# A change to a kernel

A Trainium2 kernel in raw Bass. Each change is traced through the code before it is run; then its result is given, and at the end why.

## The inputs

From the reference program:

~~~python
D_MODEL = 1024
BATCH = 1
SEQ = 2048
DEPTH = 2
GRID_W = 64
CTX_LEN = 256
N_EVEN = (DEPTH + 1) // 2
N_ODD = DEPTH // 2
EPS = 1e-6
GLA_HEADS = 4
GLA_DK = 64
GLA_DV = 128
GLA_GATE_RANK = 16
GLA_TAU = 16.0
GLA_CHUNK = 64
MLA_HEADS = 4
MLA_Q_RANK = 256
MLA_KV_RANK = 128
MLA_NOPE = 128
MLA_ROPE = 64
MLA_V = 128
ROPE_BASE = 10000.0
Q_BLOCK = 128
FOURIER_GROUPS = 4
FOURIER_GW = D_MODEL // FOURIER_GROUPS
D_FF = 2816
N_EXPERTS = 8
TOP_K = 2
D_FF_EXPERT = 3584
IN_SPLITS = (GLA_HEADS * GLA_DK, GLA_HEADS * GLA_DK, GLA_HEADS * GLA_DV, GLA_GATE_RANK, GLA_GATE_RANK,
             GLA_HEADS * GLA_DV, MLA_Q_RANK, MLA_KV_RANK, MLA_ROPE)
D_IN = (2 * GLA_HEADS * GLA_DK + 2 * GLA_HEADS * GLA_DV + 2 * GLA_GATE_RANK
        + MLA_Q_RANK + MLA_KV_RANK + MLA_ROPE)
MIX_WIDTH = GLA_HEADS * GLA_DV + MLA_HEADS * MLA_V
kernel_name = "hybrid_gla_mla_fnet_moe_dit"
~~~

The reference program's inputs, by name, type and shape:

~~~text
x: float32 [1, 2048, 1024]
c: float32 [1, 1024]
ctx: float32 [1, 256, 1024]
c_ctx: float32 [1024]
w_mod: float32 [2, 1024, 6144]
b_mod: float32 [2, 6144]
g_mix_pre: float32 [2, 1024]
g_mix_post: float32 [2, 1024]
g_ffn_pre: float32 [2, 1024]
g_ffn_post: float32 [2, 1024]
e_w_in: float32 [1, 1024, 2016]
e_w_gate_f: float32 [1, 16, 256]
e_b_gate_f: float32 [1, 256]
e_w_gate_b: float32 [1, 16, 256]
e_b_gate_b: float32 [1, 256]
e_gla_norm: float32 [1, 128]
e_q_norm: float32 [1, 256]
e_w_uq: float32 [1, 256, 768]
e_kv_norm: float32 [1, 128]
e_w_ukv: float32 [1, 128, 1024]
e_w_o: float32 [1, 1024, 1024]
e_w1: float32 [1, 1024, 2816]
e_w3: float32 [1, 1024, 2816]
e_w2: float32 [1, 2816, 1024]
o_w_o: float32 [1, 1024, 1024]
o_w_router: float32 [1, 1024, 8]
o_w1: float32 [1, 8, 1024, 3584]
o_w3: float32 [1, 8, 1024, 3584]
o_w2: float32 [1, 8, 3584, 1024]
~~~

## The kernel

This version passes the check below. Parts that the changes do not touch are left out, as marked.

~~~python
from contextlib import ExitStack
import numpy as np
import concourse.bass as bass
from concourse import mybir
F32 = mybir.dt.float32
U32 = mybir.dt.uint32
I32 = mybir.dt.int32
ALU = mybir.AluOpType
ACT = mybir.ActivationFunctionType
AXX = mybir.AxisListType.X
P = 128
BANK = 512
# ... lines 13 to 16 left out
NT = SEQ // P
NC = CTX // P
NA = NT + NC
EPS = 1e-6
HEADS = 4
DK, DV = 64, 128
RANK = 16
QR, KVR, ROPE, NOPE = 256, 128, 64, 128
D_IN = 2016
COL_Q, COL_K, COL_V, COL_Z, COL_R, COL_CQ, COL_CKV, COL_KR = 0, 256, 512, 1024, 1056, 1568, 1824, 1952
GRID_W = 64
class Memory:
    def __init__(self, nc, ctx, name):
        self.nc, self.ctx, self.name = nc, ctx, name
        self.numbers = []
        ctx.callback(self.zero)
    def zero(self):
        self.numbers.sort()
        while self.numbers:
            first = self.numbers.pop(0)
            end = first + 1
            while self.numbers and self.numbers[0] == end:
                end += 1
                self.numbers.pop(0)
            self.nc.all_engine_barrier(sems_to_clear=range(first, end))
    def sbuf(self, name, shape, dt=F32):
        return self.ctx.enter_context(self.nc.sbuf_tensor(f"{self.name}_{name}", shape, dt))
    def psum(self, name, shape, dt=F32):
        return self.ctx.enter_context(self.nc.psum_tensor(f"{self.name}_{name}", shape, dt))
    def sem(self, name):
        handle = self.ctx.enter_context(self.nc.semaphore(f"{self.name}_{name}"))
        self.numbers.append(handle.num)
        return handle
    def software_sem(self, name):
        return self.nc.alloc_semaphore(f"{self.name}_{name}")
def rows(ap, t):
    return ap.rearrange("(t p) n -> t p n", p=P)[bass.ds(t, 1)].rearrange("a p n -> p (a n)")
def enter(nc, cc, w_mod, b_mod, g_mix_pre, g_ffn_pre, g_mix_post, g_ffn_post, src, w, dst, ident_d, cols_d, gate_d):
    NB = 4
    blocks = [(b * BANK, min(D_IN, (b + 1) * BANK)) for b in range(NB)]
    WIDE = 4 * BANK
    RING = 5
# ... lines 59 to 66 left out
        W = m.sbuf("w", [P, KD, D_IN])
        X = m.sbuf("x", [P, 2, D])
# ... lines 69 to 78 left out
        ident = m.sbuf("ident", [P, P])
# ... lines 80 to 87 left out
        stat = m.sbuf("stat", [P, 2, 4])
        eps = m.sbuf("eps", [P, 1])
        psM = m.psum("psM", [P, BANK])
        psX = m.psum("psX", [P, BANK])
        psT = m.psum("psT", [P, 2, BANK])
        psO = m.psum("psO", [P, NB, BANK])
        small_in, post_in, zeroed, consts_set = (m.sem(n) for n in ("small_in", "post_in", "zeroed", "consts_set"))
        w_in = [m.sem(f"w_in{b}") for b in range(NB)]
        x_in = [m.sem(f"x_in{s}") for s in range(2)]
        c_in = [m.sem(f"c_in{s}") for s in range(RING)]
        b_in = [m.sem(f"b_in{s}") for s in range(2)]
# ... lines 99 to 101 left out
        squared, rooted, inverted, xn_done, tr_done = (m.sem(n) for n in ("squared", "rooted", "inverted", "xn_done", "tr_done"))
# ... lines 103 to 105 left out
        block = ctx.enter_context(nc.Block())
# ... lines 107 to 159 left out
        def _(pool):
            pool.memset(SIL[:, :, :], 0.0).then_inc(zeroed, 1)
            pool.memset(O[:, :, 0:COL_K], 0.0)
            pool.memset(O[:, :, COL_R:COL_CKV], 0.0).then_inc(o_cleared, 1)
            for n in range(NA):
                pool.wait_ge(banks_a, 2 * n + 2)
                pool.wait_ge(banks_v, 2 * n + 2)
                pool.dma_start(rows(dst, n), O[:, n % 2]).then_inc(o_stored[n % 2], 16)
            for s in range(2):
                pool.wait_ge(o_stored[s], 16 * (NA // 2))
# ... lines 170 to 377 left out
def dense(nc, mix_d, w_o, x0_d, gate0, cols, w1, w3, w2, gate1, x1_d, x2_d, ident_d, HX, clear):
    F = w1.shape[2]
    FW = 2 * P
    FC = F // FW
    NB = SEQ // BANK
    TB = BANK // P
    HB = BANK // 2
    HK = KD // 2
    N = FC * NB
    RING = 3
# ... lines 388 to 393 left out
    with ExitStack() as ctx:
        m = Memory(nc, ctx, "de")
        BIG = m.sbuf("big", [P, NT, D])
# ... lines 397 to 399 left out
        G = m.sbuf("g", [P, D])
        ZERO = m.sbuf("zero", [P, D])
        ident = m.sbuf("ident", [P, P])
        mod = m.sbuf("mod", [P, 2, KD])
        stat = m.sbuf("stat", [P, 2, 6, NT])
        eps = m.sbuf("eps", [P, 1])
# ... lines 406 to 416 left out
        junk = BIG[:, 15]
# ... lines 418 to 420 left out
        const_in, ident_in, g1_in, eps_set = (m.sem(n) for n in ("const_in", "ident_in", "g1_in", "eps_set"))
# ... lines 422 to 438 left out
        block = ctx.enter_context(nc.Block())
# ... lines 440 to 636 left out
        def _(act):
# ... lines 638 to 643 left out
            def norm_o(n):
# ... lines 645 to 647 left out
                nc.scalar.activation(XN[n % 2].rearrange("p (h n) -> p h n", h=2), PS[:, o_bank(n):o_bank(n) + 2], ACT.Square,
                                     accum_out=stat[:, 0, 0, n:n + 1]).then_inc(sq_o, 1)
# ... lines 650 to 720 left out
        def _(dve):
# ... lines 722 to 760 left out
            def combine(u):
# ... lines 762 to 775 left out
                nc.vector.tensor_tensor(T[:, 2], PS[:, 3, 0:HB], T[:, 1], ALU.add).then_inc(comb, 1)
# ... lines 777 to 783 left out
                nc.vector.tensor_tensor(T[:, 1], PS[:, 1 - u % 2, 0:HB], T[:, 1], ALU.add).then_inc(comb, 1)
                nc.vector.tensor_tensor(T[:, 3], PS[:, 1 - u % 2, 0:HB], T[:, 2], ALU.add).then_inc(comb, 1)
# ... lines 786 to 790 left out
                nc.vector.tensor_tensor(T[:, 1], PS[:, 2, 0:HB], T[:, 1], ALU.add).then_inc(comb, 1)
# ... lines 792 to 795 left out
                nc.vector.tensor_tensor(T[:, 2], T[:, 2], PS[:, 3, 0:HB], ALU.subtract).then_inc(comb, 1)
# ... lines 797 to 811 left out
            def add_x(t):
                dve.wait_ge(root_y, t + 1)
                nc.vector.reciprocal(stat[:, 1, 2, t:t + 1], stat[:, 1, 1, t:t + 1]).then_inc(inv_y, 1)
                dve.wait_ge(inv_y, t + 1)
                nc.vector.scalar_tensor_tensor(YA[:, t], YA[:, t], stat[:, 1, 2, t:t + 1], G[:, :], ALU.mult, ALU.mult).then_inc(scaled, 1)
# ... lines 817 to 819 left out
            def norm_x(t):
                dve.wait_ge(root_x, t + 1)
                nc.vector.reciprocal(stat[:, 1, 5, t:t + 1], stat[:, 1, 4, t:t + 1]).then_inc(inv_x, 1)
# ... lines 823 to 859 left out
        def _(pool):
# ... lines 861 to 877 left out
            for u in range(2 * N):
                weight_sums(u)
                for t in range(2 * u, min(2 * u + 2, n_clear)):
# ... lines 881 to 997 stand in the diff
    groups = [(g, min(KT, g + 4)) for g in range(0, KT, 4)]
    NCH, NG = len(chunks), len(groups)
    SCALE = float(NOPE + ROPE) ** -0.5
    NB = SEQ // BANK
# ... lines 1002 to 1014 stand in the diff
        WQ = m.sbuf("wq", [P, 2, HEADS, KVR])
        WV = m.sbuf("wv", [P, HEADS, DV])
        ident = m.sbuf("ident", [P, P])
        QPA = m.sbuf("qpa", [P, HEADS, SEQ])
        QRA = m.sbuf("qra", [P, HEADS, SEQ])
# ... lines 1020 to 1036 stand in the diff
        qp_done, qp_out = m.sem("qp_done"), m.sem("qp_out")
        s_done = m.sem("s_done")
        c_max = m.sem("c_max")
# ... lines 1040 to 1045 left out
        t_out = m.sem("t_out")
        pv_done = m.sem("pv_done")
# ... lines 1048 to 1054 stand in the diff
        block = ctx.enter_context(nc.Block())
# ... lines 1056 to 1091 stand in the diff
        def _(pool):
# ... lines 1093 to 1099 stand in the diff
                nc.gpsimd.tensor_tensor(BT[:, s, 2], B22, B12, ALU.subtract).then_inc(bt_made, 1)
                pool.wait_ge(bt_made, 4 * i + 1)
                nc.gpsimd.tensor_tensor(BT[:, s, 1], B22, BT[:, s, 0], ALU.subtract).then_inc(bt_made, 1)
                pool.wait_ge(bt_made, 4 * i + 3)
# ... lines 1104 to 1122 stand in the diff
                b, h = n // HEADS, n % HEADS
# ... lines 1124 to 1140 stand in the diff
                if u:
                    pe.wait_ge(exp_done, (u - 1) * NCH + c + 1)
                nc.tensor.matmul(ps[:, c, 0:z - a], QPA[:, h, t * P:(t + 1) * P], ckvT[:, a:z], start=True, stop=False)
            def rotary(u, c):
                t, h = u // HEADS, u % HEADS
                a, z = chunks[c]
                half = slice(c % 2 * ROPE, (c % 2 + 1) * ROPE)
                nc.tensor.matmul(ps[:, c, 0:z - a], QRA[half, h, t * P:(t + 1) * P], krT[half, a:z], start=False, stop=True).then_inc(s_done, 1)
            def turn(u, j):
# ... lines 1150 to 1155 left out
                for q in range(a, z):
                    last = nc.tensor.transpose(ps[:, 5 + k % 2, (q - a) * P:(q - a + 1) * P], PM[:, u % 2, q * P:(q + 1) * P], ident[:, :])
# ... lines 1158 to 1179 left out
            pe.wait_ge(qp_out, NB * HEADS)
            pe.wait_ge(qr_both, 32 * NROPE)
            for u in range(NU + 4):
# ... lines 1183 to 1195 left out
                for j in range(2, NG):
                    if 1 <= u <= NU:
                        turn(u - 1, j)
# ... lines 1199 to 1211 stand in the diff
                    return
                act.wait_ge(pv_done, p + 1)
# ... lines 1214 to 1224 stand in the diff
                if u < NU:
                    s = u % 2
                    act.wait_ge(neg_max, u + 1)
                    for c, (a, z) in enumerate(chunks):
                        nc.scalar.activation(PM[:, s, a:z], ps[:, c, 0:z - a], ACT.Exp, bias=top[:, s, 1:2], scale=SCALE,
# ... lines 1230 to 1245 stand in the diff
                dve.wait_ge(t_done, u * NG + j + 1)
                if j == 0 and u % 2 == 0 and p >= 2:
                    dve.wait_ge(pv_done, p - 1)
                nc.vector.tensor_copy(PT[:, p % 2, a:z, u % 2], ps[:, 5 + (u * NG + j) % 2, 0:(z - a) * P].rearrange("p (k n) -> p k n", n=P)).then_inc(t_out, 1)
            def invert(u):
# ... lines 1251 to 1254 left out
                nc.vector.reciprocal(INV[:, u:u + 1], top[:, s, 2:3]).then_inc(inv_done, 1)
# ... lines 1256 to 1273 left out
def gla(nc, proj_d, w_gate, b_gate, cum_d, rest_d, mask_d, ident_d, g, mix_d):
    C = P // 2
    QK = HEADS * DK
    W = HEADS * DV
# ... lines 1278 to 1287 left out
    with ExitStack() as ctx:
        m = Memory(nc, ctx, "gl")
        X = m.sbuf("x", [P, 2, 2 * QK])
# ... lines 1291 to 1294 left out
        LA = m.sbuf("la", [P, 2, GT, 2 * QK])
# ... lines 1296 to 1303 left out
        S = m.sbuf("s", [P, 2 * NA, HEADS, DV])
        O = m.sbuf("o", [P, NT, W])
# ... lines 1306 to 1308 left out
        ident = m.sbuf("ident", [P, P])
        one = m.sbuf("one", [P, 1])
        eps = m.sbuf("eps", [P, 1])
        G = m.sbuf("g", [P, W])
        stat = m.sbuf("stat", [P, 3, NT, HEADS])
# ... lines 1314 to 1316 left out
        psT = m.psum("psT", [P, 2, BANK])
        psS = m.psum("psS", [P, 2, BANK])
        first_in, const_in, gates_in, mask_in, gain_in = (m.sem(n) for n in ("first_in", "const_in", "gates_in", "mask_in", "gain_in"))
        wg_zeroed, zeroed, ones_set = (m.sem(n) for n in ("wg_zeroed", "zeroed", "ones_set"))
        x_in = [m.sem(f"x_in{s}") for s in range(2)]
# ... lines 1322 to 1329 left out
        outer_done, summed, squared, silu = (m.sem(n) for n in ("outer_done", "summed", "squared", "silu"))
        rooted, inverted, gained, mixed, stored = (m.sem(n) for n in ("rooted", "inverted", "gained", "mixed", "stored"))
        block = ctx.enter_context(nc.Block())
        NR = 2 * GT
        R = LA[:, :, :, :].rearrange("p a t n -> p (a t) n")
# ... lines 1335 to 1338 left out
        def _(sp):
            sp.dma_start(ident[:, :], ident_d).then_inc(first_in, 16)
            sp.dma_start(ZA[:, :, :], proj_d[:, COL_Z:COL_R].rearrange("(t p) n -> p t n", p=P)).then_inc(first_in, 16)
# ... lines 1342 to 1374 left out
        def _(pe):
# ... lines 1376 to 1472 left out
            for i, t in enumerate(backward):
                ps = psS if i % 2 else psT
# ... lines 1475 to 1502 left out
            def take(t):
                act.wait_ge(ds_done, t + 1)
                b = slot_b(2 * t)
                nc.scalar.activation(S[0:C, 2 * t:2 * t + 2].rearrange("p c h v -> p c (h v)"), psS[0:C, :], ACT.Copy)
                nc.scalar.activation(S[C:P, b:b + 2].rearrange("p c h v -> p c (h v)"), psS[C:P, :], ACT.Copy).then_inc(ds_out, 1)
# ... lines 1508 to 1642 left out
        def _(pool):
            pool.memset(WG[:, :, :, :], 0.0).then_inc(wg_zeroed, 1)
            pool.memset(AF[:, :, :], 0.0)
            pool.memset(AB[:, :, :], 0.0).then_inc(zeroed, 1)
            for t in range(NA):
                pool.wait_ge(x_in[t % 2], 16 * (t // 2 + 1))
                pool.wait_ge(exp_done, t + 1)
                for d in range(2):
                    k = X[:, t % 2, QK:2 * QK].rearrange("p (h k) -> p h k", k=DK)
                    en = EN[:, :].rearrange("p (h d k) -> p d h k", h=HEADS, d=2)[:, d]
                    last = pool.tensor_tensor(en, k, en, ALU.mult)
                last.then_inc(k_scaled, 1)
                for d in range(2):
                    k = X[:, t % 2, QK:2 * QK].rearrange("p (h k) -> p h k", k=DK)
                    er = ER[:, t % 2, 1].rearrange("p (h d k) -> p d h k", h=HEADS, d=2)[:, d]
                    last = pool.tensor_tensor(er, k, er, ALU.mult)
                last.then_inc(kh_done, 1)
# ... lines 1660 to 1665 left out
def fourier(nc, HX, tw1_d, tw2_d, dft_d, alt_d, wa_d, wb_d, x_d, order_d, gate, cols_mix, cols, w_router, iota_d, tri_d, ones_d, rows_d, level_d, x_out, xs_d,
# ... lines 1667 to 1672 left out
    TILES = [(b, t) for b, n in enumerate(BLOCKS) for t in range(n // P)]
# ... lines 1674 to 1688 left out
        G = m.sbuf("g", [P, D])
        ident = m.sbuf("ident", [P, P])
# ... lines 1691 to 1694 left out
        stat = m.sbuf("stat", [P, 6, NT])
        eps = m.sbuf("eps", [P, 1])
# ... lines 1697 to 1721 left out
        psT = m.psum("psT", [P, 2, BANK])
# ... lines 1723 to 1725 left out
        X = [HX[:, 12 + i] for i in range(4)]
        HT = [HX[:, 2 + i].rearrange("p (k n) -> p k n", k=KD) for i in range(2)]
        junk = HX[:, 4]
        WB = AT[:, :, :].rearrange("p (g h) n -> p g (h n)", h=2)
        PRE = RUN[:, len(SHIFTS) % 2, PAD:PAD + SEGS]
        w_in, const_in, tw2_in, set_up = (m.sem(n) for n in ("w_in", "const_in", "tw2_in", "set_up"))
# ... lines 1732 to 1737 left out
        x_in = [m.software_sem(f"x_in{s}") for s in range(4)]
        sq_y, root_y, inv_y, scaled, summed = (m.sem(n) for n in ("sq_y", "root_y", "inv_y", "scaled", "summed"))
        sq_x, root_x, inv_x, normed, tr_done, ht_a, ht_v = (m.sem(n) for n in ("sq_x", "root_x", "inv_x", "normed", "tr_done", "ht_a", "ht_v"))
# ... lines 1741 to 1745 left out
        block = ctx.enter_context(nc.Block())
# ... lines 1747 to 1967 left out
            def take(ch, at, n_rows, bank):
                act.wait_ge(f_done, seen[0] + 1)
                seen[0] += 1
                nc.scalar.activation(PQ[:, ch, :, at:at + n_rows], psA[:, bank % 2, 0:2 * n_rows].rearrange("p (c n) -> p c n", c=2),
                                     ACT.Copy, scale=modm[:, 1, ch:ch + 1]).then_inc(f_out, 1)
# ... lines 1973 to 2240 left out
NE = 8
# ... lines 2242 to 2265 left out
def finish(nc, ys_d, POS, GK, x_d, order_d, gate, out):
    DEPTH = 6
# ... lines 2268 to 2270 left out
        X = m.sbuf("x", [P, DEPTH, D])
        junk = m.sbuf("junk", [P, D])
        G = m.sbuf("g", [P, D])
        ORD = m.sbuf("ord", [P, NT], U32)
        stat = m.sbuf("stat", [P, 3, NT])
        eps = m.sbuf("eps", [P, 1])
        const_in, order_in, eps_set = m.sem("const_in"), m.sem("order_in"), m.sem("eps_set")
        y_in = [m.software_sem(f"y_in{s}") for s in range(DEPTH)]
        x_in = [m.sem(f"x_in{s}") for s in range(DEPTH)]
        stored = [m.software_sem(f"stored{s}") for s in range(DEPTH)]
        first, mixed, squared, rooted, inverted, scaled, summed = (
            m.sem(n) for n in ("first", "mixed", "squared", "rooted", "inverted", "scaled", "summed"))
        block = ctx.enter_context(nc.Block())
        @block.sync
        def _(sp):
            sp.dma_start(ORD[:, :], order_d).then_inc(order_in, 16)
            sp.dma_start(G[:, :], gate.rearrange("(a n) -> a n", a=1).to_broadcast([P, D])).then_inc(const_in, 16)
            for t in range(NT):
                if t >= DEPTH:
                    sp.wait_ge(stored[t % DEPTH], 16 * (t // DEPTH))
                sp.dma_start(X[:, t % DEPTH], rows(x_d, t)).then_inc(x_in[t % DEPTH], 16)
        @block.gpsimd
        def _(pool):
            def gather(t):
                if t >= DEPTH:
                    pool.wait_ge(summed, t - DEPTH + 1)
                for k in range(2):
                    pool.indirect_dma_start(out=Y[:, t % DEPTH, k], out_offset=None, in_=ys_d,
                                            in_offset=bass.IndirectOffsetOnAxis(ap=POS[:, k, t:t + 1], axis=0)).then_inc(y_in[t % DEPTH], 16)
            for t in range(DEPTH):
                gather(t)
            pool.wait_ge(order_in, 16)
            for t in range(NT):
                pool.wait_ge(summed, t + 1)
                pool.indirect_dma_start(out=out, out_offset=bass.IndirectOffsetOnAxis(ap=ORD[:, t:t + 1], axis=0),
                                        in_=X[:, t % DEPTH], in_offset=None).then_inc(stored[t % DEPTH], 16)
                if t + DEPTH < NT:
                    gather(t + DEPTH)
            for s in range(DEPTH):
                pool.wait_ge(stored[s], 16 * len(range(s, NT, DEPTH)))
        @block.scalar
        def _(act):
            act.wait_ge(eps_set, 1)
            def weigh(t):
                act.wait_ge(y_in[t % DEPTH], 32 * (t // DEPTH + 1))
                nc.scalar.activation(Y[:, t % DEPTH, 0], Y[:, t % DEPTH, 0], ACT.Copy, scale=GK[:, 0, t:t + 1]).then_inc(first, 1)
            weigh(0)
            for t in range(NT):
                if t + 1 < NT:
                    weigh(t + 1)
                act.wait_ge(mixed, t + 1)
                nc.scalar.activation(junk[:, :], Y[:, t % DEPTH, 1], ACT.Square, accum_out=stat[:, 0, t:t + 1]).then_inc(squared, 1)
                act.wait_ge(squared, t + 1)
                nc.scalar.activation(stat[:, 1, t:t + 1], stat[:, 0, t:t + 1], ACT.Sqrt, bias=eps[:, 0:1], scale=1.0 / D).then_inc(rooted, 1)
# ... lines 2325 to 2344 left out
def experts(nc, xs_d, cols, ident_d, w1, w3, w2, wt, CT, GG, GK, ys_d):
    F = w1.shape[2]
    FW = 2 * P
    FC = F // FW
    HK = KD // 2
    HM = max(HALVES)
    TILES = -(-2 * HM // P)
# ... lines 2352 to 2354 left out
    with ExitStack() as ctx:
# ... lines 2356 to 2358 left out
        X = m.sbuf("x", [P, TILES, D])
        ident = m.sbuf("ident", [P, P])
# ... lines 2361 to 2373 left out
        const_in, share, share_made = (m.sem(n) for n in ("const_in", "share", "share_made"))
        passed_sp, passed_pool, passed_act, passed_pe, passed_dve = (m.sem(n) for n in ("passed_sp", "passed_pool", "passed_act", "passed_pe", "passed_dve"))
        w1_in, w3_in, w2_in = ([m.sem(f"{n}{s}") for s in range(2)] for n in ("w1_in", "w3_in", "w2_in"))
        x_in, tr_done, half_a, half_v, t_made = (m.sem(n) for n in ("x_in", "tr_done", "half_a", "half_v", "t_made"))
# ... lines 2378 to 2386 left out
        block = ctx.enter_context(nc.Block())
# ... lines 2388 to 2418 left out
            def load_x(j):
                row = listed(sp, 0, j, ROWS_END)
                for t in range(TILES):
                    sp.dma_start(X[:, t], xs_d[bass.ds(sp.snap((row + t * P).with_bounds(min_val=0, max_val=ROWS_END + t * P)), P), :]).then_inc(x_in, 16)
# ... lines 2423 to 2681 left out
        def _(act):
            act.wait_ge(const_in, 32)
            def take(x, j, at):
                t, bank = x // 2, x if isinstance(j, int) else 7
                act.wait_ge(tr_done, x + 1 if isinstance(j, int) else j * (2 * TILES) + x + 1)
                for k in range(4, 8):
                    out = XT[:, at if isinstance(at, slice) else bass.ds(at, 1), k, t * P:(t + 1) * P].rearrange("p a n -> p (a n)")
                    last = nc.scalar.activation(out, PS[:, bank, (k - 4) * P:(k - 3) * P], ACT.Identity,
                                                bias=mod[:, 0, k:k + 1], scale=mod[:, 1, k:k + 1])
                last.then_inc(half_a, 1)
# ... lines 2692 to 2730 left out
        def _(dve):
# ... lines 2732 to 2739 left out
            def take(x, j, at):
                t, bank = x // 2, x if isinstance(j, int) else 7
                dve.wait_ge(tr_done, x + 1 if isinstance(j, int) else j * (2 * TILES) + x + 1)
                for k in range(4):
                    out = XT[:, at if isinstance(at, slice) else bass.ds(at, 1), k, t * P:(t + 1) * P].rearrange("p a n -> p (a n)")
                    last = nc.vector.tensor_scalar(out, PS[:, bank, k * P:(k + 1) * P], mod[:, 1, k:k + 1], mod[:, 0, k:k + 1], ALU.mult, ALU.add)
                last.then_inc(half_v, 1)
            def sum_parts(j, at, step):
                early = isinstance(j, int)
# ... lines 2749 to 2793 left out
            for t, h in enumerate(HALVES):
                n, ahead = sized(dve, t)
                parts = outs(h)
# ... lines 2797 to 2886 left out
def build(nc, a, out):
    def scratch(name, shape):
        return nc.dram_tensor(name, shape, F32).ap()
    cols = scratch("cols", [2, 2, P, 2, 2, KD])
    gate = scratch("gate", [2, 2, D])
    proj = scratch("proj", [NA * P, D_IN])
    mix = scratch("mix", [SEQ, D])
# ... lines 2894 to 2896 left out
    xs, ys = scratch("xs", [(NE * NT + SPARE) * P, D]), scratch("ys", [(NE * NT + SPARE) * P, D])
    wt = nc.dram_tensor("wt", [NE, a["o_w2"].shape[1] // (2 * P), P, 4, BANK], F32).ap()
    ident = a["ident"]
    enter(nc, a["cc"], a["w_mod"], a["b_mod"], a["g_mix_pre"], a["g_ffn_pre"], a["g_mix_post"], a["g_ffn_post"], a["xall"], a["e_w_in"], proj,
# ... lines 2901 to 2912 stand in the diff
        CT, GG = m.sbuf("ct", [1, 4, LIST], I32), m.sbuf("gg", [P, 3, NT])
        RI = m.sbuf("ri", [1, LIST + SEGS])
        with ExitStack() as inner:
            HX = Memory(nc, inner, "hx").sbuf("h", [P, NT, D])
            dense(nc, mix, a["e_w_o"], x[0], gate[0, 0], cols[0, 1, :, 0], a["e_w1"], a["e_w3"], a["e_w2"], gate[0, 1], x[1], x[2], ident, HX,
                  (xs, ys))
            fourier(nc, HX, a["tw1"], a["tw2"], a["dft"], a["alt"], a["w_fold_a"], a["w_fold_b"], x[2], a["order"], gate[1, 0],
                    cols[1, 0, :, 0], cols[1, 1, :, 0], a["o_w_router"], a["iota8"], a["tri"], a["ones"], a["rows"], a["level"], x[3], xs,
                    POS, CT, RI, GG, ident)
        experts(nc, xs, cols[1, 1, :, 0], ident, a["o_w1"], a["o_w3"], a["o_w2"], wt, CT, GG, GK, ys)
        finish(nc, ys, POS, GK, x[3], a["order"], gate[1, 1], x[4])
def constants():
    f = np.float32
    c = {"ident": np.eye(P, dtype=f), "iota8": np.arange(8, dtype=f)[None], "ones": np.ones((P, P), f),
         "tri": np.triu(np.ones((P, P), f), 1), }
    first = [e * SEQ for e in range(NE)] + [NE * SEQ]
    c["rows"] = np.concatenate([np.arange(LIST), np.array([first] * NS).reshape(-1)]).astype(f)[None]
# ... lines 2930 to 2941 left out
    tok = np.arange(SEQ)
# ... lines 2943 to 2946 left out
    S = np.concatenate([-sin[:, :q], sin[:, :q], -sin[:, q:], sin[:, q:]], 1).astype(f)
# ... lines 2948 to 2951 left out
    for d, upto, after in (("f", j <= i, j > i), ("b", j >= i, j < i)):
# ... lines 2953 to 3018 left out
~~~

## The check

Each version is built for the chip and then run in the instruction-level simulator with its race detector on. The run must end, and the outputs must be finite and agree with the reference within bounds. A version can fail by a data race, a semaphore race, a deadlock, NaN or inf, wrong values, a read of memory that it has not written, or a refusal by the build. The simulator fills memory that was never written with NaN and refuses most reads of bytes that still belong to an earlier tile.

## Change 1, to the kernel above

~~~diff
--- before.py
+++ after.py
@@ -881,117 +881,11 @@
                     for c in clear:
                         pool.dma_start(rows(c, t), ZERO[:, :]).then_inc(cleared, 16)
             pool.wait_ge(cleared, 16 * n_clear * len(clear))
-def mla_prepare(nc, proj_d, q_norm, kv_norm, rope_tok, ident_d, ckvT, krT, ckv, cqT):
-    W = D_IN - COL_CQ
+def mla(nc, proj_d, q_norm, kv_norm, rope_tok, w_uqT, w_uq_rope, w_ukT, w_ukv, rope_feat, ident_d, mix_d, w2_d, wt_d):
+    WX = D_IN - COL_CQ
     KV, KR = COL_CKV - COL_CQ, COL_KR - COL_CQ
-    RING = 4
-    with ExitStack() as ctx:
-        m = Memory(nc, ctx, "mp")
-        X = m.sbuf("x", [P, RING, W])
-        RT = m.sbuf("rt", [P, NA, 2, ROPE])
-        N = m.sbuf("n", [P, 2, QR])
-        R = m.sbuf("r", [P, 2, 2, ROPE])
-        RD = m.sbuf("rd", [P, 2, 2, ROPE])
-        junk = m.sbuf("junk", [P, QR])
-        junk2 = m.sbuf("junk2", [P, KVR])
-        G = m.sbuf("g", [P, KVR])
-        qn = m.sbuf("qn", [P, 2])
-        ident = m.sbuf("ident", [P, P])
-        stat = m.sbuf("stat", [P, NA, 6])
-        eps = m.sbuf("eps", [P, 1])
-        psT = m.psum("psT", [P, 2, BANK])
-        psK = m.psum("psK", [P, 2, BANK])
-        psR = m.psum("psR", [P, 2, BANK])
-        const_in, rt_in, eps_set = m.sem("const_in"), m.sem("rt_in"), m.sem("eps_set")
-        x_in = [m.sem(f"x_in{s}") for s in range(RING)]
-        squared, rooted, inverted, parts = (m.sem(n) for n in ("squared", "rooted", "inverted", "parts"))
-        ready, tr_done, out_a, out_v = (m.sem(n) for n in ("ready", "tr_done", "out_a", "out_v"))
-        block = ctx.enter_context(nc.Block())
-        @block.sync
-        def _(sp):
-            def load(n):
-                if n >= RING:
-                    sp.wait_ge(ready, n - RING + 1)
-                    sp.wait_ge(squared, 2 * (n - RING + 1))
-                sp.dma_start(X[:, n % RING], rows(proj_d[:, COL_CQ:D_IN], n)).then_inc(x_in[n % RING], 16)
-            load(0)
-            sp.dma_start(ident[:, :], ident_d).then_inc(const_in, 16)
-            sp.dma_start(G[:, :], kv_norm.to_broadcast([P, KVR])).then_inc(const_in, 16)
-            sp.dma_start(qn[:, :], q_norm).then_inc(const_in, 16)
-            load(1)
-            sp.dma_start(RT[:, :], rope_tok.rearrange("(t p) a n -> p t a n", p=P)).then_inc(rt_in, 16)
-            for n in range(2, NA):
-                load(n)
-        @block.scalar
-        def _(act):
-            act.wait_ge(const_in, 48)
-            act.wait_ge(eps_set, 1)
-            def square(n):
-                x = X[:, n % RING]
-                act.wait_ge(x_in[n % RING], 16 * (n // RING + 1))
-                nc.scalar.activation(junk[:, 0:QR], x[:, 0:QR], ACT.Square, accum_out=stat[:, n, 0:1]).then_inc(squared, 1)
-                nc.scalar.activation(junk2[:, :], x[:, KV:KV + KVR], ACT.Square, accum_out=stat[:, n, 1:2]).then_inc(squared, 1)
-                act.wait_ge(squared, n * 2 + 2)
-                nc.scalar.activation(stat[:, n, 2:3], stat[:, n, 0:1], ACT.Sqrt, bias=eps[:, 0:1], scale=1.0 / QR)
-                nc.scalar.activation(stat[:, n, 3:4], stat[:, n, 1:2], ACT.Sqrt, bias=eps[:, 0:1], scale=1.0 / KVR).then_inc(rooted, 1)
-            def take(n):
-                act.wait_ge(tr_done, n + 1)
-                for k in range(2):
-                    nc.scalar.activation(cqT[:, k, n * P:(n + 1) * P], psT[:, n % 2, k * P:(k + 1) * P], ACT.Copy, scale=qn[:, k:k + 1])
-                nc.scalar.activation(krT[:, n * P:(n + 1) * P], psR[:, n % 2, 0:P], ACT.Copy).then_inc(out_a, 1)
-            square(0)
-            square(1)
-            for n in range(NA):
-                if n + 2 < NA:
-                    square(n + 2)
-                take(n)
-        @block.vector
-        def _(dve):
-            nc.vector.memset(eps[:, :], EPS).then_inc(eps_set, 1)
-            dve.wait_ge(const_in, 48)
-            def normalise(n):
-                s = n % 2
-                x = X[:, n % RING]
-                dve.wait_ge(rooted, n + 1)
-                nc.vector.reciprocal(stat[:, n, 4:6], stat[:, n, 2:4]).then_inc(inverted, 1)
-                if n == 0:
-                    dve.wait_ge(rt_in, 16)
-                if n >= 2:
-                    dve.wait_ge(tr_done, n - 1)
-                kr = x[:, KR:KR + ROPE].rearrange("p (a u n) -> p a u n", a=2, u=2)
-                sn = RT[:, n, 1].rearrange("p (a u n) -> p a u n", a=2, u=2)
-                r1 = R[:, s, 1].rearrange("p (a u n) -> p a u n", a=2, u=2)
-                nc.vector.tensor_tensor(R[:, s, 0], x[:, KR:KR + ROPE], RT[:, n, 0], ALU.mult)
-                nc.vector.tensor_tensor(r1[:, :, 0], kr[:, :, 1], sn[:, :, 0], ALU.mult)
-                nc.vector.tensor_tensor(r1[:, :, 1], kr[:, :, 0], sn[:, :, 1], ALU.mult).then_inc(parts, 1)
-                dve.wait_ge(inverted, n + 1)
-                nc.vector.tensor_scalar(N[:, s], x[:, 0:QR], stat[:, n, 4:5], None, ALU.mult)
-                nc.vector.scalar_tensor_tensor(ckv[:, n], x[:, KV:KV + KVR], stat[:, n, 5:6], G[:, :], ALU.mult, ALU.mult)
-                dve.wait_ge(parts, n + 1)
-                nc.vector.tensor_tensor(RD[:, s], R[:, s, 0:1].to_broadcast([P, 2, ROPE]), R[:, s, 1:2].to_broadcast([P, 2, ROPE]),
-                                        ALU.add).then_inc(ready, 1)
-            def take(n):
-                dve.wait_ge(tr_done, n + 1)
-                nc.vector.tensor_copy(ckvT[:, n * P:(n + 1) * P], psK[:, n % 2, 0:P]).then_inc(out_v, 1)
-            normalise(0)
-            for n in range(NA):
-                if n + 1 < NA:
-                    normalise(n + 1)
-                take(n)
-        @block.tensor
-        def _(pe):
-            pe.wait_ge(const_in, 48)
-            for n in range(NA):
-                s = n % 2
-                pe.wait_ge(ready, n + 1)
-                if n >= 2:
-                    pe.wait_ge(out_a, n - 1)
-                    pe.wait_ge(out_v, n - 1)
-                for k in range(2):
-                    nc.tensor.transpose(psT[:, s, k * P:(k + 1) * P], N[:, s, k * P:(k + 1) * P], ident[:, :])
-                nc.tensor.transpose(psK[:, s, 0:P], ckv[:, n], ident[:, :])
-                nc.tensor.transpose(psR[:, s, 0:P], RD[:, s].rearrange("p a n -> p (a n)"), ident[:, :]).then_inc(tr_done, 1)
-def mla_attend(nc, w_uqT, w_uq_rope, w_ukT, w_ukv, rope_feat, ident_d, ckvT, krT, ckv, cqT, mix_d, w2_d, wt_d):
+    XR = 4
+    AHEAD = NC + 4
     KT = NA
     KEYS = KT * P
     chunks = [(c * BANK, min(KEYS, (c + 1) * BANK)) for c in range((KEYS + BANK - 1) // BANK)]
@@ -1002,13 +896,20 @@
     NU = NT * HEADS
     NP = NU // 2
     HALF = KT // 2
-    RING = 3
-    HB = BANK // 2
+    RING = 2
     FC = w2_d.shape[1] // (2 * P)
-    PIECES = NE * FC * 2
+    PIECES = NE * FC
     PER_T = PIECES // NT
     with ExitStack() as ctx:
         m = Memory(nc, ctx, "ma")
+        ckvT, krT, ckv = m.sbuf("ckvT", [P, NA * P]), m.sbuf("krT", [P, NA * P]), m.sbuf("ckv", [P, NA, P])
+        cqT = m.sbuf("cqT", [P, 2, NA * P])
+        R = m.sbuf("r", [P, 2, 2, ROPE])
+        RD = m.sbuf("rd", [P, 2, 2, ROPE])
+        G = m.sbuf("g", [P, KVR])
+        qn = m.sbuf("qn", [P, 2])
+        norms = m.sbuf("norms", [P, NA, 6])
+        eps = m.sbuf("eps", [P, 1])
         WUT = m.sbuf("wut", [P, HEADS, QR])
         WUR = m.sbuf("wur", [P, 2, 2, HEADS * ROPE])
         WKT = m.sbuf("wkt", [P, HEADS, KVR])
@@ -1020,17 +921,27 @@
         PM = m.sbuf("pm", [P, 2, KEYS])
         PT = m.sbuf("pt", [P, 2, KT, 2, P])
         OL = m.sbuf("ol", [P, 2, P])
-        MX = m.sbuf("mx", [P, HEADS * DV])
+        MX = m.sbuf("mx", [P, 2, HEADS * DV])
         stat = m.sbuf("stat", [P, 2, 2, 8])
         top = m.sbuf("top", [P, 2, 4])
         INV = m.sbuf("inv", [P, NU])
-        BR = m.sbuf("br", [P, RING, 2, 2, HB])
-        BT = m.sbuf("bt", [P, RING, 4, HB])
+        BT = m.sbuf("bt", [P, RING, 4, BANK])
         ps = m.psum("ps", [P, 8, BANK])
         RF = PT[:, 0].rearrange("p k h n -> p (k h n)")[:, 0:2 * SEQ].rearrange("p (a n) -> p a n", a=2)
         QC = PM[:, 0, 0:2 * BANK].rearrange("p (s n) -> p s n", s=2)
         QS = PM[:, 1, 0:2 * BANK].rearrange("p (s n) -> p s n", s=2)
+        BR = cqT[:, :, :].rearrange("p k n -> p (k n)")[:, 0:RING * 4 * BANK].rearrange("p (s h c n) -> p s h c n", s=RING, h=2, c=2)
+        early = PT[:, 1].rearrange("p k h n -> p (k h n)")
+        X = early[:, 0:XR * WX].rearrange("p (s n) -> p s n", s=XR)
+        RT = early[:, XR * WX:XR * WX + NA * 2 * ROPE].rearrange("p (t a n) -> p t a n", t=NA, a=2)
+        N = early[:, XR * WX + NA * 2 * ROPE:XR * WX + NA * 2 * ROPE + 2 * QR].rearrange("p (s n) -> p s n", s=2)
+        junk = PM[:, 0, 2 * BANK:2 * BANK + QR]
+        junk2 = PM[:, 1, 2 * BANK:2 * BANK + KVR]
         psO = ps[:, 7]
+        first_in, rt_in, eps_set = m.sem("first_in"), m.sem("rt_in"), m.sem("eps_set")
+        x_in = [m.sem(f"x_in{s}") for s in range(XR)]
+        squared, rooted, inverted, parts = (m.sem(n) for n in ("squared", "rooted", "inverted", "parts"))
+        ready, tr_done, out_a, out_v = (m.sem(n) for n in ("ready", "tr_done", "out_a", "out_v"))
         key_in, const_in = m.sem("key_in"), m.sem("const_in")
         wq_done, wq_out = m.sem("wq_done"), m.sem("wq_out")
         qr_done, qr_part, qr_out, qr_both = m.sem("qr_done"), m.sem("qr_part"), m.sem("qr_out"), m.sem("qr_both")
@@ -1048,7 +959,7 @@
         ol_out = m.sem("ol_out")
         av_done = m.sem("av_done")
         av_out = m.sem("av_out")
-        m_out = m.sem("m_out")
+        m_out = [m.sem(f"m_out{s}") for s in range(2)]
         b_in = [m.sem(f"b_in{s}") for s in range(RING)]
         bt_made = m.sem("bt_made")
         bt_stored = [m.sem(f"bt_stored{s}") for s in range(RING)]
@@ -1056,36 +967,51 @@
         NROPE = 2 * NB
         @block.sync
         def _(sp):
+            def load_x(n):
+                if n >= XR:
+                    sp.wait_ge(ready, n - XR + 1)
+                    sp.wait_ge(squared, 2 * (n - XR + 1))
+                sp.dma_start(X[:, n % XR], rows(proj_d[:, COL_CQ:D_IN], n)).then_inc(x_in[n % XR], 16)
+            load_x(0)
+            sp.dma_start(ident[:, :], ident_d).then_inc(first_in, 16)
+            sp.dma_start(G[:, :], kv_norm.to_broadcast([P, KVR])).then_inc(first_in, 16)
+            sp.dma_start(qn[:, :], q_norm).then_inc(first_in, 16)
+            load_x(1)
+            sp.dma_start(RT[:, :], rope_tok.rearrange("(t p) a n -> p t a n", p=P)).then_inc(rt_in, 16)
+            for n in range(2, XR):
+                load_x(n)
             sp.dma_start(WUT[:, :, :], w_uqT).then_inc(key_in, 16)
             sp.dma_start(WKT[:, :, :], w_ukT).then_inc(key_in, 16)
             sp.dma_start(WUR[:, :, :, :], w_uq_rope.rearrange("(k p) a n -> p k a n", p=P)).then_inc(const_in, 16)
             sp.dma_start(RF[:, :, :], rope_feat).then_inc(const_in, 16)
             sp.dma_start(WV[:, :], w_ukv.rearrange("c (h n) -> c h n", h=HEADS)[:, :, NOPE:NOPE + DV]).then_inc(const_in, 16)
-            sp.dma_start(ident[:, :], ident_d).then_inc(const_in, 16)
+            for n in range(XR, NA):
+                load_x(n)
             for r in range(NROPE):
                 b, i = r // 2, r % 2
                 tok = slice(b * BANK, (b + 1) * BANK)
                 sp.wait_ge(qr_out, r + 1)
                 sp.dma_start(QRA[ROPE:P, 2 * i, tok], QRA[0:ROPE, 2 * i, tok]).then_inc(qr_both, 16)
                 sp.dma_start(QRA[0:ROPE, 2 * i + 1, tok], QRA[ROPE:P, 2 * i + 1, tok]).then_inc(qr_both, 16)
-            w2v = w2_d.rearrange("e (f h p) (c z n) -> (e f) z p h c n", p=P, h=2, c=2, z=2)
-            wtv = wt_d.rearrange("e f p q (z n) -> (e f) z p q n", z=2)
+            w2v = w2_d.rearrange("e (f h p) n -> (e f) p h n", p=P, h=2)
+            wtv = wt_d.rearrange("e f p q n -> (e f) p q n")
             def load_piece(i):
                 if i >= RING:
                     sp.wait_ge(bt_made, 4 * (i - RING + 1))
-                for h in range(2):
-                    sp.dma_start(BR[:, i % RING, h], w2v[i // 2, i % 2, :, h]).then_inc(b_in[i % RING], 16)
+                sp.dma_start(BR[:, i % RING].rearrange("p h c n -> p h (c n)"), w2v[i]).then_inc(b_in[i % RING], 16)
+            sp.wait_ge(qp_done, NB * HEADS)
             for i in range(RING):
                 load_piece(i)
             for t in range(NT):
                 for i in range(t * PER_T, (t + 1) * PER_T):
                     sp.wait_ge(bt_made, 4 * (i + 1))
-                    sp.dma_start(wtv[i // 2, i % 2], BT[:, i % RING]).then_inc(bt_stored[i % RING], 16)
+                    sp.dma_start(wtv[i], BT[:, i % RING]).then_inc(bt_stored[i % RING], 16)
                     if i + RING < PIECES:
                         load_piece(i + RING)
                 sp.wait_ge(av_out, (t + 1) * HEADS)
-                sp.dma_start(rows(mix_d[:, HEADS * DV:2 * HEADS * DV], t), MX[:, :]).then_inc(m_out, 16)
-            sp.wait_ge(m_out, 16 * NT)
+                sp.dma_start(rows(mix_d[:, HEADS * DV:2 * HEADS * DV], t), MX[:, t % 2]).then_inc(m_out[t % 2], 16)
+            for s in range(2):
+                sp.wait_ge(m_out[s], 16 * (NT // 2))
             for s in range(RING):
                 sp.wait_ge(bt_stored[s], 16 * len(range(s, PIECES, RING)))
         @block.gpsimd
@@ -1093,7 +1019,7 @@
             for i in range(PIECES):
                 s = i % RING
                 B11, B12, B21, B22 = (BR[:, s, h, c] for h in range(2) for c in range(2))
-                pool.wait_ge(b_in[s], 32 * (i // RING + 1))
+                pool.wait_ge(b_in[s], 16 * (i // RING + 1))
                 if i >= RING:
                     pool.wait_ge(bt_stored[s], 16 * (i // RING))
                 nc.gpsimd.tensor_tensor(BT[:, s, 0], B12, B11, ALU.subtract).then_inc(bt_made, 1)
@@ -1104,19 +1030,33 @@
                 nc.gpsimd.tensor_tensor(BT[:, s, 3], BT[:, s, 1], B21, ALU.subtract).then_inc(bt_made, 1)
         @block.tensor
         def _(pe):
-            pe.wait_ge(key_in, 32)
-            for k in range(2):
-                for h in range(HEADS):
-                    last = nc.tensor.matmul(ps[:, k, h * KVR:(h + 1) * KVR], WUT[:, h, k * P:(k + 1) * P], WKT[:, h], start=True, stop=True)
-                last.then_inc(wq_done, 1)
+            pe.wait_ge(first_in, 48)
+            def turn_keys(n):
+                s = n % 2
+                pe.wait_ge(ready, n + 1)
+                if n >= 2:
+                    pe.wait_ge(out_a, n - 1)
+                    pe.wait_ge(out_v, n - 1)
+                for k in range(2):
+                    nc.tensor.transpose(ps[:, 6 + s, k * P:(k + 1) * P], N[:, s, k * P:(k + 1) * P], ident[:, :])
+                nc.tensor.transpose(ps[:, 6 + s, 2 * P:3 * P], ckv[:, n], ident[:, :])
+                nc.tensor.transpose(ps[:, 6 + s, 3 * P:4 * P], RD[:, s].rearrange("p a n -> p (a n)"), ident[:, :]).then_inc(tr_done, 1)
+            def query_weights():
+                pe.wait_ge(key_in, 32)
+                for k in range(2):
+                    for h in range(HEADS):
+                        last = nc.tensor.matmul(ps[:, k, h * KVR:(h + 1) * KVR], WUT[:, h, k * P:(k + 1) * P], WKT[:, h], start=True, stop=True)
+                    last.then_inc(wq_done, 1)
             def rope_query(r):
                 b, i = r // 2, r % 2
                 tok = slice(CTX + b * BANK, CTX + (b + 1) * BANK)
+                if r % 2 == 0:
+                    pe.wait_ge(out_a, AHEAD + 4 * b)
                 if r >= 2:
                     pe.wait_ge(qr_part, r - 1)
                 for a in range(2):
                     for k in range(2):
-                        last = nc.tensor.matmul(ps[:, 4 + 2 * (r % 2) + a], WUR[:, k, a, i * P:(i + 1) * P], cqT[:, k, tok],
+                        last = nc.tensor.matmul(ps[:, 2 + 2 * (r % 2) + a], WUR[:, k, a, i * P:(i + 1) * P], cqT[:, k, tok],
                                                 start=k == 0, stop=k == 1)
                 last.then_inc(qr_done, 1)
             def latent_query(n):
@@ -1124,17 +1064,31 @@
                 tok = slice(CTX + b * BANK, CTX + (b + 1) * BANK)
                 if n == 0:
                     pe.wait_ge(wq_out, 2)
-                if n >= 4:
-                    pe.wait_ge(qp_out, n - 3)
+                if n >= 2:
+                    pe.wait_ge(qp_out, n - 1)
                 for k in range(2):
-                    last = nc.tensor.matmul(ps[:, n % 4], WQ[:, k, h], cqT[:, k, tok], start=k == 0, stop=k == 1)
+                    last = nc.tensor.matmul(ps[:, n % 2], WQ[:, k, h], cqT[:, k, tok], start=k == 0, stop=k == 1)
                 last.then_inc(qp_done, 1)
-            pe.wait_ge(const_in, 64)
+            def next_keys(b, i):
+                if AHEAD + 4 * b + i < NA:
+                    turn_keys(AHEAD + 4 * b + i)
+            for n in range(AHEAD):
+                turn_keys(n)
+            query_weights()
+            pe.wait_ge(const_in, 48)
             for b in range(NB):
                 rope_query(2 * b)
+                next_keys(b, 0)
+                latent_query(b * HEADS)
+                next_keys(b, 1)
                 rope_query(2 * b + 1)
-                for h in range(HEADS):
-                    latent_query(b * HEADS + h)
+                latent_query(b * HEADS + 1)
+                next_keys(b, 2)
+                latent_query(b * HEADS + 2)
+                next_keys(b, 3)
+                latent_query(b * HEADS + 3)
+            pe.wait_ge(out_a, NA)
+            pe.wait_ge(out_v, NA)
             def latent(u, c):
                 t, h = u // HEADS, u % HEADS
                 a, z = chunks[c]
@@ -1199,13 +1153,46 @@
                     weigh(u, 2 * j - 1, 2 * j + 1)
         @block.scalar
         def _(act):
+            act.wait_ge(first_in, 48)
+            act.wait_ge(eps_set, 1)
+            def square(n):
+                x = X[:, n % XR]
+                act.wait_ge(x_in[n % XR], 16 * (n // XR + 1))
+                nc.scalar.activation(junk, x[:, 0:QR], ACT.Square, accum_out=norms[:, n, 0:1]).then_inc(squared, 1)
+                nc.scalar.activation(junk2, x[:, KV:KV + KVR], ACT.Square, accum_out=norms[:, n, 1:2]).then_inc(squared, 1)
+                act.wait_ge(squared, n * 2 + 2)
+                nc.scalar.activation(norms[:, n, 2:3], norms[:, n, 0:1], ACT.Sqrt, bias=eps[:, 0:1], scale=1.0 / QR)
+                nc.scalar.activation(norms[:, n, 3:4], norms[:, n, 1:2], ACT.Sqrt, bias=eps[:, 0:1], scale=1.0 / KVR).then_inc(rooted, 1)
+            def take_keys(n):
+                if n + 2 < NA:
+                    square(n + 2)
+                act.wait_ge(tr_done, n + 1)
+                for k in range(2):
+                    nc.scalar.activation(cqT[:, k, n * P:(n + 1) * P], ps[:, 6 + n % 2, k * P:(k + 1) * P], ACT.Copy, scale=qn[:, k:k + 1])
+                nc.scalar.activation(krT[:, n * P:(n + 1) * P], ps[:, 6 + n % 2, 3 * P:4 * P], ACT.Copy).then_inc(out_a, 1)
+            def next_keys(b, i):
+                if AHEAD + 4 * b + i < NA:
+                    take_keys(AHEAD + 4 * b + i)
+            def take_query(n):
+                b, h = n // HEADS, n % HEADS
+                act.wait_ge(qp_done, n + 1)
+                nc.scalar.activation(QPA[:, h, b * BANK:(b + 1) * BANK], ps[:, n % 2], ACT.Copy).then_inc(qp_out, 1)
+            square(0)
+            square(1)
+            for n in range(AHEAD):
+                take_keys(n)
             for k in range(2):
                 act.wait_ge(wq_done, k + 1)
                 nc.scalar.activation(WQ[:, k].rearrange("p h n -> p (h n)"), ps[:, k], ACT.Copy).then_inc(wq_out, 1)
-            for n in range(NB * HEADS):
-                b, h = n // HEADS, n % HEADS
-                act.wait_ge(qp_done, n + 1)
-                nc.scalar.activation(QPA[:, h, b * BANK:(b + 1) * BANK], ps[:, n % 4], ACT.Copy).then_inc(qp_out, 1)
+            for b in range(NB):
+                next_keys(b, 0)
+                take_query(b * HEADS)
+                next_keys(b, 1)
+                take_query(b * HEADS + 1)
+                next_keys(b, 2)
+                take_query(b * HEADS + 2)
+                next_keys(b, 3)
+                take_query(b * HEADS + 3)
             def finish(u):
                 p = (u - 5) // 2
                 if u % 2 == 0 or p < 0:
@@ -1214,11 +1201,11 @@
                 nc.scalar.activation(OL[:, :, :].rearrange("p h n -> p (h n)"), psO[:, 0:2 * P], ACT.Copy).then_inc(ol_out, 1)
                 act.wait_ge(inv_done, 2 * p + 2)
                 act.wait_ge(av_done, p + 1)
-                if p % 2 == 0 and p:
-                    act.wait_ge(m_out, p // 2 * 16)
+                if p % 2 == 0 and p >= 4:
+                    act.wait_ge(m_out[p // 2 % 2], p // 4 * 16)
                 for i in range(2):
                     v = 2 * p + i
-                    nc.scalar.activation(MX[:, v % HEADS * DV:(v % HEADS + 1) * DV], psO[:, (2 + i) * P:(3 + i) * P], ACT.Copy,
+                    nc.scalar.activation(MX[:, v // HEADS % 2, v % HEADS * DV:(v % HEADS + 1) * DV], psO[:, (2 + i) * P:(3 + i) * P], ACT.Copy,
                                          scale=INV[:, v:v + 1]).then_inc(av_out, 1)
             for u in range(NU + 4):
                 finish(u)
@@ -1230,16 +1217,57 @@
                                              accum_out=stat[:, s, 1, c:c + 1]).then_inc(exp_done, 1)
         @block.vector
         def _(dve):
-            dve.wait_ge(const_in, 64)
-            for r in range(NROPE):
+            nc.vector.memset(eps[:, :], EPS).then_inc(eps_set, 1)
+            dve.wait_ge(first_in, 48)
+            def normalise(n):
+                s = n % 2
+                x = X[:, n % XR]
+                dve.wait_ge(rooted, n + 1)
+                nc.vector.reciprocal(norms[:, n, 4:6], norms[:, n, 2:4]).then_inc(inverted, 1)
+                if n == 0:
+                    dve.wait_ge(rt_in, 16)
+                if n >= 2:
+                    dve.wait_ge(tr_done, n - 1)
+                kr = x[:, KR:KR + ROPE].rearrange("p (a u n) -> p a u n", a=2, u=2)
+                sn = RT[:, n, 1].rearrange("p (a u n) -> p a u n", a=2, u=2)
+                r1 = R[:, s, 1].rearrange("p (a u n) -> p a u n", a=2, u=2)
+                nc.vector.tensor_tensor(R[:, s, 0], x[:, KR:KR + ROPE], RT[:, n, 0], ALU.mult)
+                nc.vector.tensor_tensor(r1[:, :, 0], kr[:, :, 1], sn[:, :, 0], ALU.mult)
+                nc.vector.tensor_tensor(r1[:, :, 1], kr[:, :, 0], sn[:, :, 1], ALU.mult).then_inc(parts, 1)
+                dve.wait_ge(inverted, n + 1)
+                nc.vector.tensor_scalar(N[:, s], x[:, 0:QR], norms[:, n, 4:5], None, ALU.mult)
+                nc.vector.scalar_tensor_tensor(ckv[:, n], x[:, KV:KV + KVR], norms[:, n, 5:6], G[:, :], ALU.mult, ALU.mult)
+                dve.wait_ge(parts, n + 1)
+                nc.vector.tensor_tensor(RD[:, s], R[:, s, 0:1].to_broadcast([P, 2, ROPE]), R[:, s, 1:2].to_broadcast([P, 2, ROPE]),
+                                        ALU.add).then_inc(ready, 1)
+            def take_keys(n):
+                if n + 1 < NA:
+                    normalise(n + 1)
+                dve.wait_ge(out_a, n + 1)
+                nc.vector.tensor_copy(ckvT[:, n * P:(n + 1) * P], ps[:, 6 + n % 2, 2 * P:3 * P]).then_inc(out_v, 1)
+            def next_keys(b, i):
+                if AHEAD + 4 * b + i < NA:
+                    take_keys(AHEAD + 4 * b + i)
+            def rotate(r):
                 b, i = r // 2, r % 2
                 tok = slice(b * BANK, (b + 1) * BANK)
                 dve.wait_ge(qr_done, r + 1)
-                nc.vector.tensor_tensor(QC[:, r % 2], ps[:, 4 + 2 * (r % 2)], RF[:, 0, tok], ALU.mult)
-                nc.vector.tensor_tensor(QS[:, r % 2], ps[:, 5 + 2 * (r % 2)], RF[:, 1, tok], ALU.mult).then_inc(qr_part, 1)
+                nc.vector.tensor_tensor(QC[:, r % 2], ps[:, 2 + 2 * (r % 2)], RF[:, 0, tok], ALU.mult)
+                nc.vector.tensor_tensor(QS[:, r % 2], ps[:, 3 + 2 * (r % 2)], RF[:, 1, tok], ALU.mult).then_inc(qr_part, 1)
                 dve.wait_ge(qr_part, r + 1)
                 nc.vector.tensor_tensor(QRA[0:ROPE, 2 * i, tok], QC[0:ROPE, r % 2], QS[0:ROPE, r % 2], ALU.add)
                 nc.vector.tensor_tensor(QRA[ROPE:P, 2 * i + 1, tok], QC[ROPE:P, r % 2], QS[ROPE:P, r % 2], ALU.add).then_inc(qr_out, 1)
+            normalise(0)
+            for n in range(AHEAD):
+                take_keys(n)
+            dve.wait_ge(const_in, 48)
+            for b in range(NB):
+                rotate(2 * b)
+                next_keys(b, 0)
+                next_keys(b, 1)
+                rotate(2 * b + 1)
+                next_keys(b, 2)
+                next_keys(b, 3)
             def copy(u, j):
                 p = u // 2
                 a, z = groups[j]
@@ -2901,12 +2929,8 @@
           ident, cols, gate)
     gla(nc, proj, (a["e_w_gate_f"], a["e_w_gate_b"]), (a["e_b_gate_f"], a["e_b_gate_b"]), (a["cum_f"], a["cum_b"]),
         (a["rest_f"], a["rest_b"]), a["mask"], ident, a["e_gla_norm"], mix)
-    with ExitStack() as ctx:
-        m = Memory(nc, ctx, "mla")
-        ckvT, krT, ckv = m.sbuf("ckvT", [P, NA * P]), m.sbuf("krT", [P, NA * P]), m.sbuf("ckv", [P, NA, P])
-        cqT = m.sbuf("cqT", [P, 2, NA * P])
-        mla_prepare(nc, proj, a["q_norm"], a["e_kv_norm"], a["rope_tok"], ident, ckvT, krT, ckv, cqT)
-        mla_attend(nc, a["w_uqT"], a["w_uq_rope"], a["w_ukT"], a["e_w_ukv"], a["rope_feat"], ident, ckvT, krT, ckv, cqT, mix, a["o_w2"], wt)
+    mla(nc, proj, a["q_norm"], a["e_kv_norm"], a["rope_tok"], a["w_uqT"], a["w_uq_rope"], a["w_ukT"], a["e_w_ukv"], a["rope_feat"], ident,
+        mix, a["o_w2"], wt)
     with ExitStack() as ctx:
         m = Memory(nc, ctx, "moe")
         POS, GK = m.sbuf("pos", [P, 2, NT], U32), m.sbuf("gk", [P, 2, NT])
~~~

### Trace

1. Hunks in order.
- `mla_prepare` is removed and merged into `mla`, with `XR = 4` and `AHEAD = NC + 4` = 6.
- `RING` goes 3→2 and `PIECES = NE * FC` = 8·14 = 112, so `PER_T` = 7. `ckvT, krT, ckv, cqT, R, RD, G, qn, norms, eps` move into pool "ma".
- `MX` gets two slots and `BT` is [P,2,4,512]. `BR` aliases `cqT`, `X, RT, N` alias `PT[:, 1]`, and `junk, junk2` alias `PM`. New semaphores are added.
- `m_out` becomes a pair.
- SP: the x ring is added, `ident` moves to `first_in`, `load_piece` is one DMA, and `qp_done` gates it.
- Pool: the `b_in` wait goes 32→16.
- PE: `turn_keys` writes banks 6/7, `rope_query` banks 2–5 and `latent_query` banks 0/1, interleaved.
- ACT: `square`, `take_keys`, `take_query`, and the `MX` slot.
- DVE: `normalise`, `take_keys`, `rotate`.
- `build` calls `mla`.

2. SBUF, in fp32 words per partition.
- ckvT, krT, ckv: 2304 each. cqT 4608, R 256, RD 256, G 128.
- WUT 1024, WUR 1024, WKT 512, WQ 1024, WV 512, ident 128.
- QPA 8192, QRA 8192, PM 4608, PT 9216, OL 256, MX 1024, BT 4096.
- qn 2, norms 108, eps 1, stat 32, top 8, INV 64.
- The sum is 52183 words = 208,732 B. The Trainium skill, page "SBUF — State Buffer", gives about 208 KiB usable, which is 212,992 B. The margin is about 4 KiB.
- The old total was 51,944 words (BR and BT 3072 each, MX 512, no prepare tiles). Growth is 956 B, and the new total fits.

3. Alias bounds.
- `WX` = 2016−1568 = 448. `X` takes 0..1792, `RT` 1792..4096 (18·128) and `N` 4096..4608. `PT[:, 1]` holds 18·2·128 = 4608, an exact fit.
- `RF` lies in `PT[:, 0]`, which is disjoint.
- `BR` needs 4096 of the 4608 words of `cqT`.
- `junk` starts at column 1024 of `PM[:, 0]`, past `QC` (0..1024). `junk2` sits likewise past `QS`.

4. Counts. `first_in` has 3 DMAs = 48, `const_in` 3 = 48 and `key_in` 2 = 32. Each wait asks for the full sum. `b_in[s]` gets one DMA per piece, so `16 * (i // RING + 1)` is correct. Each `m_out[s]` ends at 8·16 = `16 * (NT // 2)`.

5. Banks 6/7: can two engines meet in one bank?
- PE fills columns 0..512 of bank 6+s and increments `tr_done` on the last transpose.
- ACT reads after `tr_done ≥ n+1`. DVE reads only after `dve.wait_ge(out_a, n + 1)`, so the two readers are serialised. The page "PSUM — Partial Sum Buffer" requires this even for reads against reads.
- PE rewrites at n+2 after `out_a ≥ n+1` and `out_v ≥ n+1`.
- `N[:, s]` and `RD[:, s]` are rewritten after `tr_done ≥ n−1`.
- `junk` is rewritten by `square(n+1)` after ACT itself waited `squared ≥ 2n+2`.

6. Banks 0–5.
- `query_weights` writes banks 0 and 1. ACT reads them after `wq_done`. `latent_query(0)` waits `wq_out ≥ 2`, which also covers n=1 on bank 1 and the read of `WQ`.
- For n≥2, `qp_out ≥ n−1` frees bank n%2.
- `rope_query(r)` uses banks 2,3 or 4,5. `qr_part ≥ r−1` follows DVE's second read of that pair.
- Is `cqT` ready? At b=0 the tokens are 256..768, tiles 2..5, and the wait is `out_a ≥ 6`. At b=3 the tokens run to 2304, tile 17, and the wait is `out_a ≥ 18`. The latent queries of block b follow that wait in PE's stream.

7. Deadlock by hand.
- SP: `load_x(n)` needs `ready ≥ n−3` and `squared ≥ 2(n−3)`.
- ACT `take_keys(n)` runs `square(n+2)` first, which needs load n+2, hence `normalise(n−2)`. DVE does that inside `take_keys(n−3)`, which is earlier.
- PE `turn_keys(n)` needs `normalise(n)`. That sits in DVE `take_keys(n−1)` before its `out_a` wait and needs `rooted ≥ n+1` from ACT `take_keys(n−2)`.
- b=0, PE: rope 0, key 6, latent 0, key 7, rope 1, latent 1, key 8, latent 2, key 9, latent 3. ACT: key 6, q0, key 7, q1, key 8, q2, key 9, q3. DVE: rot 0, key 6, key 7, rot 1, key 8, key 9.
- PE key 6 needs normalise 6 (DVE key 5, prologue). Key 7 needs normalise 7 in DVE key 6, after rot 0, which needs only rope 0.
- Key 8 needs normalise 8 (DVE key 7), which needs square 8 (ACT key 6) and `tr_done ≥ 7`. Key 9 needs DVE key 8, after rot 1, and rope 1 is already issued.
- Latent 2 needs q0, and ACT reaches q0 after key 6.
- Rope 2 needs `out_a ≥ 10`: ACT key 9 follows q2 and `tr_done ≥ 10`, both before it.
- At b=3 the keys are 18 and up, so they are skipped. No cycle appears.

8. `BR` overwrites `cqT`: is every reader done?
- The gate is `sp.wait_ge(qp_done, NB * HEADS)`, which is 16, raised by the last matmul of `latent_query(15)`.
- The page "TensorE: Matmul & The Clock Gate" states that matmuls end in program order, so rope 7 and all earlier latent reads of `cqT` are complete.
- ACT's writes precede PE's wait `out_a ≥ 18` at rope 6.
- Ring reuse: load i waits `bt_made ≥ 4(i−1)`, all four ops of piece i−2. `BT` slot reuse waits `bt_stored[s] ≥ 16·(i//2)`.
- `w2v[i]` is [128,2,1024], matching `h (c n)`. With c=2 and n=512, each `B11..B22` is 512 wide and `wtv[i]` is [128,4,512].

9. Handover to the attention loop.
- Before it, PE waits `out_a ≥ 18`, `out_v ≥ 18`, `qp_out ≥ 16` and `qr_both ≥ 32 * NROPE`. `qr_both` follows SP's waits on `qr_out ≥ 8`, so banks 0–7, `ckvT`, `krT`, `QC` and `QS` are all settled.
- `ckv` is covered by `ready ≥ 18`.
- ACT's first `Exp` into `PM` overwrites `junk` after ACT's own `squared ≥ 36` wait.
- DVE's `copy` into `PT[:, 1]` (u=2) waits `t_done`, from PE transposes issued after turn 17 read `N`. ACT's reads of `X` ended before `rooted ≥ 18`, which DVE waited on. DVE's own reads ended with `ready` 18, seen by PE before `t_done`.
- The remaining loop lines 1150–1198 are partly left out.

10. `MX` slots.
- Pair p writes v = 2p, 2p+1 into slot (p//2)%2.
- p=0..3 fill slots 0 and 1 fresh. p=4 (tile 2) waits `m_out[0] ≥ 16`, and p=6 waits `m_out[1] ≥ 16`. p=30 (tile 15) waits `m_out[1] ≥ 112`, the seven stores of tiles 1..13.
- Odd p follows its even partner's wait.
- Store t+2 on a semaphore is issued only after `av_out`, which follows ACT's wait on store t. One DMA per semaphore is in flight, so no wait is ambiguous.

11. Weighing. No certain fault appears. The riskiest new access is the DMA of `BR` over `cqT`, closed by `sp.wait_ge(qp_done, NB * HEADS)`. Next is the shared bank 6/7, closed by `dve.wait_ge(out_a, n + 1)`. Space fits with about 4 KiB to spare. The version should pass.

Verdict before the run: it passes the check (chance of passing: 80 in 100).

### Result

The version passed the check. It also gave the right result on a Trainium2 chip.

## Why change 1 passed

A near version failed with a data race:

~~~text
PsumBankConflict: PSUM bank conflict (core 0): Activation READ(ma_ps) and the earlier DVE READ(ma_ps) both use PSUM bank 6, partitions 0-31, and nothing orders them: the earlier instruction is DVE instruction #753 and engine Activation is only synchronized with DVE instructions through #745.
Prior Instruction I-10545 : DVE TensorCopy wait:S[ma_tr_done]>=1 out=[dt.float32@ma_ckvT_set:[[2304, 128], [1, 128]]] in=[dt.float32@ma_ps_set+3328:[[4096, 128], [1, 128]]]  update:S[ma_out_v]++1
[cut]
~~~

From that version to this one:

~~~diff
--- before.py
+++ after.py
@@ -1244,5 +1244,5 @@
                 if n + 1 < NA:
                     normalise(n + 1)
-                dve.wait_ge(tr_done, n + 1)
+                dve.wait_ge(out_a, n + 1)
                 nc.vector.tensor_copy(ckvT[:, n * P:(n + 1) * P], ps[:, 6 + n % 2, 2 * P:3 * P]).then_inc(out_v, 1)
             def next_keys(b, i):
~~~

The tightest place is the shared PSUM bank. Before the change each key tile had three PSUM tensors: ScalarE read `psT` and `psR`, VectorE read `psK`. Both engines could wait on `tr_done` alone, because they read different banks. The change packs all four transposes into `ps[:, 6 + s]`. ScalarE reads columns 0..256 and 384..512, VectorE reads 256..384.

The rule comes from the Trainium skill, page "PSUM — Partial Sum Buffer": two engines in one bank and quadrant at once raise a collision error, even when both only read and their columns are disjoint. The message agrees with it.

The near version kept `dve.wait_ge(tr_done, n + 1)`. The message names that copy: I-10545, waiting `ma_tr_done>=1`, writing `ma_ckvT`, reading `ma_ps` at offset 3328 = 6·512 + 256, so tile 0 in bank 6. The Activation read is likely one in ScalarE's `take_keys(0)`, released by the same `tr_done` count and not ordered with the copy.

This version waits `dve.wait_ge(out_a, n + 1)`. ScalarE raises `out_a` on its last read of the bank, itself after `act.wait_ge(tr_done, n + 1)`, so the copy follows both the transposes and ScalarE's reads. TensorE refills the bank two tiles later, after `pe.wait_ge(out_a, n - 1)` and `pe.wait_ge(out_v, n - 1)`. The near version on a chip: not run.

The trace in hindsight. Step 5 decided it: it named `dve.wait_ge(out_a, n + 1)` as the line that serialises the two readers of banks 6/7, and the near version failed exactly there. Step 11 ranked that access second, behind the `BR` load over `cqT`; a version without the `qp_done` gate is not run. One step held a false count, in step 2; it did not touch the verdict.

Step 2 rested on the skill's approximate usable size and on the printed tiles alone; the new sum of 52,183 words recounts correctly, but the old total is 52,968 words, not 51,944, so the change shrinks the total by 3,140 B instead of growing it by 956 B. The build settles that the new total fits. Step 9 rested partly on left-out loop lines, as it stated; the race detector found nothing there. The pass also confirms the deadlock walk of step 7.

To carry over. When a change packs PSUM outputs from separate banks into one bank, list every engine that reads it and find a wait chain between the readers. A common wait on the producer's semaphore does not order them, even for disjoint columns.
